# A change to a kernel

A Trainium2 kernel in Tile. Each change is traced through the code before it is run; then its result is given, and at the end why.

## The inputs

From the reference program:

~~~python
D_MODEL = 1024
BATCH = 1
SEQ = 256
DEPTH = 2
DEC_BATCH = 1
DEC_SEQ = 1024
PAST_LEN = 256
GRID_W = 64
POOL_WINDOWS = (2, 4, 8, 16)
N_POOL_GROUPS = len(POOL_WINDOWS)
POOL_WIDTH = D_MODEL // 4
POOL_GROUP = POOL_WIDTH // N_POOL_GROUPS
ATTN_WIDTH = D_MODEL // 2
N_HEADS = 4
V_DIM = ATTN_WIDTH // N_HEADS
QK_DIM = V_DIM // 2
Q_BLOCK = 128
ROPE_BASE = 10000.0
ROPE_AXIS_DIM = QK_DIM // 2
CHUNK = 128
SGU_WIDTH = D_MODEL // 4
SGU_GROUPS = 4
SGU_GROUP_DIM = SGU_WIDTH // SGU_GROUPS
QK_WIDTH = N_HEADS * 2 * QK_DIM
IN_WIDTH = POOL_WIDTH + 2 * QK_WIDTH + ATTN_WIDTH + 2 * SGU_WIDTH
MIX_WIDTH = POOL_WIDTH + ATTN_WIDTH + SGU_WIDTH
SPLITS = (POOL_WIDTH, POOL_WIDTH + QK_WIDTH, POOL_WIDTH + 2 * QK_WIDTH,
          POOL_WIDTH + 2 * QK_WIDTH + ATTN_WIDTH)
D_FF = -(-8 * D_MODEL // (3 * 256)) * 256
N_MOD = 6
EPS = 1e-6
kernel_name = "hybrid_pool_diffattn_sgu_prefix_dit_step"
~~~

The reference program's inputs, by name, type and shape:

~~~text
x_prompt: float32 [1, 256, 1024]
x_sample: float32 [1, 1024, 1024]
cache_k: float32 [1, 2, 256, 4, 128]
cache_v: float32 [1, 2, 256, 4, 128]
c: float32 [1, 1024]
c_ctx: float32 [1024]
norm1_g: float32 [2, 1024]
w_ada: float32 [2, 1024, 6144]
b_ada: float32 [2, 6144]
w_in: float32 [2, 1024, 2304]
w_pool: float32 [2, 4, 64, 64]
pool_scale: float32 [2, 256]
lam_q1: float32 [2, 64]
lam_k1: float32 [2, 64]
lam_q2: float32 [2, 64]
lam_k2: float32 [2, 64]
subln_g: float32 [2, 128]
sgu_norm_g: float32 [2, 256]
w_sgu: float32 [2, 4, 128, 128]
b_sgu: float32 [2, 4, 128]
w_out: float32 [2, 1024, 1024]
norm2_g: float32 [2, 1024]
w_ffn_in: float32 [2, 1024, 5632]
w_ffn_out: float32 [2, 2816, 1024]
final_g: float32 [1024]
~~~

## The kernel

This version passes the check below. Parts that the changes do not touch are left out, as marked.

~~~python
import math
from contextlib import ExitStack
import numpy as np
import concourse.bass as bass
import concourse.bacc as bacc
import concourse.tile as tile
from concourse import mybir
from concourse.bass_utils import run_bass_kernel_spmd
F32 = mybir.dt.float32
F32R = mybir.dt.float32r
AF = mybir.ActivationFunctionType
ALU = mybir.AluOpType
AX = mybir.AxisListType
PSUM = bass.MemoryType.PSUM
DRAM = bass.MemoryType.DRAM
P = 128
D = 1024
KD = D // P
DEPTH = 2
SEQ = 256
DEC = 1024
T = SEQ + DEC
PAST = 256
NH = 4
DFF = 2816
NF = DFF // P
NKEY = PAST + DEC
GRID_W = 64
EPS = 1e-6
CH = ((0, 256), (256, 512), (768, 512))
COND = (0, 1, 1)
WINDOWS = (2, 4, 8, 16)
PADW = 8 + SEQ + 8 + DEC + 8
PADO = (8, 8 + SEQ + 8, 8 + SEQ + 8 + 512)
SWAP = [(i + 16) % 32 for i in range(32)]
C_N1, C_N2, C_NF = 0, 16, 32
C_ADA, C_PS, C_SUB, C_BS = 40, 136, 140, 142
C_IW, C_RT = 150, 152
NCOL = 152 + 2 * 16
def build(tc, d):
    nc = tc.nc
    V, S, G, PE = nc.vector, nc.scalar, nc.gpsimd, nc.tensor
    top = ExitStack()
    cp = top.enter_context(tc.tile_pool(name="cp", bufs=1))
    sm = top.enter_context(tc.tile_pool(name="sm", bufs=2))
    wp = top.enter_context(tc.tile_pool(name="wp", bufs=1))
    actp = top.enter_context(tc.tile_pool(name="actp", bufs=1))
    psb = top.enter_context(tc.tile_pool(name="psb", bufs=2, space=PSUM))
    dr = top.enter_context(tc.tile_pool(name="dr", bufs=1, space=DRAM))
    top.enter_context(tc.manual_schedule(engines={mybir.EngineType.PE}))
    uid = [0]
    def nm(s):
        uid[0] += 1
        return f"{s}_{uid[0]}"
    def opened(stack, name, **kw):
        return stack.enter_context(tc.tile_pool(name=nm(name), bufs=1, reuse_waits="tile", **kw))
    def psum(tag="b", pool=None):
        return (pool or psb).tile([P, 512], F32, tag=tag, name=nm("ps"))
    condr = cp.tile([P, KD, 2], F32, name="condr")
    nc.sync.dma_start(condr, d["condT"])
    cols = cp.tile([P, NCOL], F32, name="cols")
    nc.scalar.dma_start(cols, d["cols"])
    ident = cp.tile([P, P], F32, name="ident")
    nc.scalar.dma_start(ident, d["ident"])
    misc = cp.tile([P, 10], F32, name="misc")
# ... lines 66 to 72 left out
    mods = [cp.tile([P, 48, 2], F32, name=f"mod{l}") for l in range(DEPTH)]
    A1 = [cp.tile([P, KD, 2], F32, name=f"A1_{l}") for l in range(DEPTH)]
    A2 = [cp.tile([P, KD, 2], F32, name=f"A2_{l}") for l in range(DEPTH)]
    KS = [dr.tile([2, NH, P, SEQ + NKEY], F32R, name=f"KS{l}") for l in range(DEPTH)]
    QS = [dr.tile([2, NH, P, T], F32R, name=f"QS{l}") for l in range(DEPTH)]
    VS = [dr.tile([T, NH * P], F32, name=f"VS{l}") for l in range(DEPTH)]
    MS = [dr.tile([2, 4, P, T], F32R, name=f"MS{l}") for l in range(DEPTH)]
    XS = dr.tile([D, T], F32, name="XS")
    def ld(dst, src):
        nc.sync.dma_start(dst.bitcast(F32), src.bitcast(F32))
    def raw_slab(src):
        raw = wp.tile([P, 1024], F32, tag="raw", bufs=2, name=nm("raw"))
        nc.sync.dma_start(raw, src)
        return raw
    def split(hi, lo, src):
        S.copy(hi, src)
        V.tensor_sub(lo, src, hi.bitcast(F32))
    def load_w(src):
        raw = raw_slab(src)
        w = wp.tile([P, 2, 1024], F32R, tag="w", bufs=4, name=nm("w"))
        split(w[:, 0], w[:, 1], raw)
        return w
    def mm3(ps, ops):
        n = 3 * len(ops)
        i = 0
        for wh, wl, xh, xl in ops:
            for a, b in ((wl, xh), (wh, xl), (wh, xh)):
                PE.matmul(ps, lhsT=a, rhs=b, start=(i == 0), stop=(i == n - 1))
                i += 1
    def wslice(w, k):
        return w[:, 0, k * P:(k + 1) * P], w[:, 1, k * P:(k + 1) * P]
    def proj(ps, w, h):
        mm3(ps, [wslice(w, k) + (h[:, 0, k], h[:, 1, k]) for k in range(KD)])
    def act_tiles(nme):
        return [actp.tile([P, 2, KD, n], F32R, tag=f"act{c}", name=nm(nme))
                for c, (t0, n) in enumerate(CH)]
    def rsqrt(r, t, v, eps, eps_col):
        S.activation(r, v, AF.Sqrt, bias=eps_col)
        V.reciprocal(r, r)
        V.scalar_tensor_tensor(t, in0=v, scalar=eps, in1=r, op0=ALU.add, op1=ALU.mult)
        V.scalar_tensor_tensor(t, in0=t, scalar=-0.5, in1=r, op0=ALU.mult, op1=ALU.mult)
        V.scalar_tensor_tensor(r, in0=t, scalar=1.5, in1=r, op0=ALU.add, op1=ALU.mult)
    scond = cp.tile([P, KD, 32], F32, name="scond")
    V.memset(scond, 0.0)
    S.activation(scond[:, :, 0:2], condr, AF.Silu)
    def ada_first(pool):
        ps = psum()
        for k in range(KD):
            for u in range(2):
                wt = pool.tile([P, 1024], F32, tag="adaw", bufs=5, name=nm("adaw"))
# ... lines 123 to 127 left out
        row = pool.tile([P, 512], F32, tag="nt", bufs=2, name=nm("adar"))
        S.copy(row, ps)
        pt = psb.tile([P, 4, 4, 32], F32, tag="b", name=nm("adat"))
# ... lines 131 to 136 left out
    def ada_cond(pool):
        condb = pool.tile([P, 2, D], F32, name=nm("condb"))
        nc.gpsimd.dma_start(condb, d["cond"].partition_broadcast(P))
        S.activation(condb, condb, AF.Silu)
        return condb
    def ada_row(l, j, condb, pool, tag):
        wt = raw_slab(d["w_adaT"][l, j])
        junk = pool.tile([P, 512], F32, tag=tag, bufs=2, name=nm("adaj"))
        for q in range(2):
            acc = cols[:, C_ADA + l * 48 + j:C_ADA + l * 48 + j + 1]
            for u in range(2):
                o = mods[l][:, j, q:q + 1]
                V.tensor_tensor_reduce(
                    out=junk, in0=wt[:, u * 512:(u + 1) * 512], in1=condb[:, q, u * 512:(u + 1) * 512],
                    scale=1.0, scalar=acc, op0=ALU.mult, op1=ALU.add, accum_out=o)
                acc = o
    def gain(dst, l, col, g0):
        for q in range(2):
            V.scalar_tensor_tensor(
                dst[:, :, q], in0=mods[l][:, g0:g0 + KD, q], scalar=1.0,
                in1=cols[:, col:col + KD], op0=ALU.add, op1=ALU.mult)
    class Norm:
        def __init__(self, pool, acc, x, c):
            self.pool, self.x, self.c, self.n = pool, x, c, CH[c][1]
            self.acc = acc
        def sq(self, k, eng):
            if k == 0:
                S.activation(self.acc, self.x[:, 0], AF.Square)
            else:
                t = self.pool.tile([P, 512], F32, tag="nt", bufs=2, name=nm("nsq"))[:, :self.n]
                S.activation(t, self.x[:, k], AF.Square)
                eng.tensor_add(self.acc, self.acc, t)
        def sqs(self):
            for k in range(KD):
                self.sq(k, V if k % 2 else G)
        def stat(self):
            nt = self.n // P
            st = psb.tile([P, 4, 2], F32, tag="b", name=nm("nst"))
            for i in range(nt):
                PE.matmul(st[:, i], lhsT=self.acc[:, i * P:(i + 1) * P], rhs=ones_d, start=True, stop=True)
            self.rs = sm.tile([P, 4], F32, tag="nrs", name=nm("nrs"))
            t = sm.tile([P, 4], F32, tag="nrt", name=nm("nrt"))
            rsqrt(self.rs[:, :nt], t[:, :nt], st[:, :nt, 0], EPS, epst)
        def rows(self):
            self.rb = psum()[:, :self.n]
            for i in range(self.n // P):
                PE.transpose(self.rb[:, i * P:(i + 1) * P], self.rs[:, i:i + 1].to_broadcast([P, P]), ident)
        def mod(self, h, l, Ag, sh0):
            self.rows()
            q = COND[self.c]
            for k in range(KD):
                t = self.pool.tile([P, 512], F32, tag="nt", bufs=2, name=nm("nt"))[:, :self.n]
                V.scalar_tensor_tensor(t, in0=self.x[:, k], scalar=Ag[l][:, k, q:q + 1], in1=self.rb,
                                       op0=ALU.mult, op1=ALU.mult)
                sh = mods[l][:, sh0 + k, q:q + 1]
                S.activation(h[:, 0, k], t, AF.Identity, bias=sh)
                V.scalar_tensor_tensor(h[:, 1, k], in0=t, scalar=sh, in1=h[:, 0, k].bitcast(F32),
                                       op0=ALU.add, op1=ALU.subtract)
    def norms(pool, xs, bufs=3):
        acc = pool.tile([P, 2, T], F32, tag="ft", bufs=bufs, name=nm("nacc"))
        return [Norm(pool, acc[:, 0, t0:t0 + n], xs[c], c) for c, (t0, n) in enumerate(CH)]
    def lam_setup(pool, l):
        lamv = pool.tile([P, 320], F32, tag="wsr", name=nm("lamv"))
        nc.gpsimd.dma_start(lamv[:, :256], d["lamv"][l].partition_broadcast(P))
        e = sm.tile([P, 2], F32, tag="le", name=nm("le"))
        for i in range(2):
            b = 2 * i * 64
            V.tensor_tensor_reduce(out=lamv[:, 256:], in0=lamv[:, b:b + 64], in1=lamv[:, b + 64:b + 128],
                                   scale=1.0, scalar=0.0, op0=ALU.mult, op1=ALU.add,
                                   accum_out=e[:, i:i + 1])
        S.activation(e, e, AF.Exp)
        li = 0.8 - 0.6 * math.exp(-0.3 * l)
        t = sm.tile([P, 1], F32, tag="lt", name=nm("lt"))
        V.tensor_sub(t, e[:, 0:1], e[:, 1:2])
        V.tensor_scalar(nlam[l], t, li, -1.0, op0=ALU.add, op1=ALU.mult)
        V.tensor_scalar_mul(subg[l], cols[:, C_SUB + l:C_SUB + l + 1], 1.0 - li)
    def scores(ps, kb, aq, m, q0, nkey):
        for o in range(0, nkey, 512):
            n = min(512, nkey - o)
            for p in range(2):
                PE.matmul(ps[:, o:o + n], lhsT=aq[:, m, q0:q0 + P], rhs=kb[m][1 - p][:, o:o + n],
                          start=(p == 0), stop=(p == 1))
    def row_max(ps, st, m, nkey):
        V.reduce_max(st[:, m:m + 1], ps[:, :nkey], axis=AX.X, negate=True)
    def row_exp(E, ps, st, m, nkey):
        S.activation(E, ps[:, :nkey], AF.Exp, bias=st[:, m:m + 1], accum_out=st[:, 2 + m:3 + m])
    def combine(l, E, st):
        c = sm.tile([P, 2], F32, tag="ac", name=nm("ac"))
        V.reciprocal(c[:, 0:1], st[:, 3:4])
        V.scalar_tensor_tensor(c[:, 1:2], in0=st[:, 2:3], scalar=nlam[l], in1=c[:, 0:1],
                               op0=ALU.mult, op1=ALU.mult)
        V.scalar_tensor_tensor(E[0], in0=E[1], scalar=c[:, 1:2], in1=E[0], op0=ALU.mult, op1=ALU.add)
    def flip(pool, E, b, nb, bufs=3):
        tp = psum()
        for i in range(nb):
            PE.transpose(tp[:, i * P:(i + 1) * P], E[0][:, (b + i) * P:(b + i + 1) * P], ident)
        pt = pool.tile([P, 512], F32, tag="pt", bufs=bufs, name=nm("pt"))
        S.copy(pt[:, :nb * P], tp[:, :nb * P])
        return pt
    def weigh(o, pt, vt, b, nb, nk):
        for i in range(nb):
            PE.matmul(o[:, :P], lhsT=vt(b + i), rhs=pt[:, i * P:(i + 1) * P],
                      start=(b + i == 0), stop=(b + i == nk - 1))
    def out_stat(pool, o, s1, var, bufs=2):
        ps = psb.tile([P, 8, 2], F32, tag="b", name=nm("ost"))
        for b in range(2):
            sq = pool.tile([P, 512], F32, tag="oy", bufs=bufs, name=nm("osq"))
            S.activation(sq, o[:, b * 512:(b + 1) * 512], AF.Square)
            for i in range(4):
                PE.matmul(ps[:, 4 * b + i], lhsT=sq[:, i * P:(i + 1) * P], rhs=ones_e,
                          start=True, stop=True)
        V.tensor_mul(var, s1, s1)
        V.scalar_tensor_tensor(var, in0=var, scalar=EPS, in1=ps[:, :, 0], op0=ALU.mult, op1=ALU.add)
    def out_norm(l, y, o, r):
        rb = psum()
        for i in range(4):
            PE.transpose(rb[:, i * P:(i + 1) * P], r[:, i:i + 1].to_broadcast([P, P]), ident)
        V.scalar_tensor_tensor(y, in0=o, scalar=subg[l], in1=rb, op0=ALU.mult, op1=ALU.mult)
    def load_x(pools, src):
        out = []
        for c, (t0, n) in enumerate(CH):
            x = pools[c].tile([P, KD, n], F32, name=nm("x"))
            out.append((x, lambda x=x, t0=t0, n=n: nc.sync.dma_start(
                x, src[:, t0:t0 + n].rearrange("(k p) t -> p k t", p=P))))
        return [o[0] for o in out], [o[1] for o in out]
# ... lines 262 to 269 left out
    gain(A1[0], 0, C_N1, KD)
    ns[0].stat()
    ns[0].mod(hs[0], 0, A1, 0)
    uvw = [load_w(d["w_vuv"][0, 1, j]) for j in range(4)]
# ... lines 274 to 278 left out
    for l in range(DEPTH):
# ... lines 280 to 282 left out
        def apsum():
            return pa.tile([P, 512], F32, tag="a", bufs=6, name=nm("pa"))
        def token_mm(w, c, i):
            ps = apsum()
            mm3(ps, [(hs[c][:, 0, k, i * P:(i + 1) * P], hs[c][:, 1, k, i * P:(i + 1) * P],
                      w[k // 2][:, 0, (k % 2) * 512:(k % 2 + 1) * 512],
                      w[k // 2][:, 1, (k % 2) * 512:(k % 2 + 1) * 512]) for k in range(KD)])
            return ps
        def hook():
            if hooks:
                hooks.pop(0)()
                if not hooks:
                    xp.close()
        uv = {}
        order = [(c, i) for c in range(2) for i in range(CH[c][1] // P)]
# ... lines 298 to 308 left out
        rows = list(range(2 * KD, 4 * KD)) if l == 0 else []
        def ada_some(n):
            for _ in range(min(n, len(rows))):
                ada_row(0, rows.pop(0), condb, ap, "vt")
        sgg = gp.tile([P, 256], F32, name=nm("sgg"))
        nc.gpsimd.dma_start(sgg, d["sgu_g"][l].partition_broadcast(P))
        wsr = gp.tile([P, 4, P], F32, tag="wsr", name=nm("wsr"))
        nc.gpsimd.dma_start(wsr, d["w_sgu"][l])
        wsg = gp.tile([P, 2, 4, P], F32R, name=nm("wsg"))
        split(wsg[:, 0], wsg[:, 1], wsr)
        def stage(c, j, hl):
            t0, n = CH[c]
            for i in range(2):
                nc.gpsimd.dma_start(MS[l][i, j, :, t0:t0 + n], hl[:, i])
        gl, vn, vh = {}, {}, {}
        def uv_tile(c, i):
            if i == 0:
                gl[c] = gp.tile([P, 4, 512], F32, tag="gl", bufs=2, name=nm("gl"))
            ps = uv.pop((c, i)) if (c, i) in uv else token_mm(uvw, c, i)
            S.activation(gl[c][:, i], ps, AF.Gelu_apprx_tanh)
        def sgu_norm(c):
            nt = CH[c][1] // P
            g = gl[c]
            mv = sm.tile([P, 4, 2], F32, tag="smv", name=nm("smv"))
            for i in range(nt):
                bs = sm.tile([P, 6], F32, tag="sbs", name=nm("sbs"))
                V.bn_stats(bs, g[:, i, 256:512])
                V.bn_aggr(mv[:, i], bs)
            rs = sm.tile([P, 4], F32, tag="srs", name=nm("srs"))
            rt = sm.tile([P, 4], F32, tag="srt", name=nm("srt"))
            rsqrt(rs[:, :nt], rt[:, :nt], mv[:, :nt, 1], EPS, epst)
            vn[c] = gp.tile([P, 4, 256], F32, tag="vn", name=nm("vn"))
            for i in range(nt):
                V.tensor_scalar(vn[c][:, i], g[:, i, 256:512], mv[:, i, 0:1], rs[:, i:i + 1],
                                op0=ALU.subtract, op1=ALU.mult)
                G.tensor_mul(vn[c][:, i], vn[c][:, i], sgg)
            vh[c] = gp.tile([P, 2, 4, 256], F32R, tag="vh", name=nm("vh"))
            split(vh[c][:, 0, :nt], vh[c][:, 1, :nt], vn[c][:, :nt])
        def sgu_mix(c):
            nt = CH[c][1] // P
            for g in range(4):
                gs = slice(g * 64, (g + 1) * 64)
                ps = apsum().rearrange("p (a b) -> p a b", b=64)[:, :nt]
                mm3(ps, [(wsg[:, 0, g], wsg[:, 1, g], vh[c][:, 0, :nt, gs], vh[c][:, 1, :nt, gs])])
                V.scalar_tensor_tensor(vn[c][:, :nt, gs], in0=ps,
                                       scalar=cols[:, C_BS + l * 4 + g:C_BS + l * 4 + g + 1],
                                       in1=gl[c][:, :nt, gs], op0=ALU.add, op1=ALU.mult)
        def sgu_out(c):
            n = CH[c][1]
            for j in range(2):
                ps = apsum()
                for i in range(n // P):
                    PE.transpose(ps[:, i * P:(i + 1) * P], vn[c][:, i, j * P:(j + 1) * P], ident)
                ev = ap.tile([P, 2, 512], F32R, tag="ev", bufs=2, name=nm("ev"))[:, :, :n]
                split(ev[:, 0], ev[:, 1], ps[:, :n])
                stage(c, 2 + j, ev)
        px, psa, psb_ = {}, {}, {}
        def pool_proj(j, w, c):
            if c == 0:
                px[j] = pp.tile([P, PADW], F32, tag="xpd", name=nm("xpd"))
                G.memset(px[j], 0.0)
            ps = apsum()[:, :CH[c][1]]
            proj(ps, w, hs[c])
            S.copy(px[j][:, PADO[c]:PADO[c] + CH[c][1]], ps)
        halves = (slice(0, 64), slice(64, 128))
        def pool_sums(j):
            x = px[j]
            sa = psa[j] = pp.tile([P, PADW], F32, tag="sa", name=nm("sa"))
            sb = psb_[j] = pp.tile([P, PADW], F32, tag="sb", name=nm("sb"))
            V.tensor_add(sa[:, 1:PADW], x[:, 0:PADW - 1], x[:, 1:PADW])
            if j == 0:
                V.tensor_add(sb[64:, 2:PADW - 1], sa[64:, 1:PADW - 2], sa[64:, 3:PADW])
            else:
                V.tensor_add(sb[:, 2:PADW - 1], sa[:, 1:PADW - 2], sa[:, 3:PADW])
                V.tensor_add(sa[:, 4:PADW - 3], sb[:, 2:PADW - 5], sb[:, 6:PADW - 1])
                V.tensor_add(sb[64:, 8:PADW - 7], sa[64:, 4:PADW - 11], sa[64:, 12:PADW - 3])
            for half, s in zip(halves, (sa, sb)):
                rt = C_RT + j * 16
                for lo_, ln in ((PADO[0], SEQ), (PADO[1], DEC)):
                    V.tensor_mul(s[half, lo_:lo_ + 8], s[half, lo_:lo_ + 8], cols[half, rt:rt + 8])
                    V.tensor_mul(s[half, lo_ + ln - 8:lo_ + ln], s[half, lo_ + ln - 8:lo_ + ln],
                                 cols[half, rt + 8:rt + 16])
                V.scalar_tensor_tensor(s[half, 8:PADW - 8], in0=s[half, 8:PADW - 8],
                                       scalar=cols[half, C_IW + j:C_IW + j + 1],
                                       in1=x[half, 8:PADW - 8], op0=ALU.mult, op1=ALU.subtract)
        def pool_out(j, c):
            n = CH[c][1]
            scl = cols[:, C_PS + l * 2 + j:C_PS + l * 2 + j + 1]
            hl = ap.tile([P, 2, 512], F32R, tag="ev", bufs=2, name=nm("ph"))[:, :, :n]
            for half, s in zip(halves, (psa[j], psb_[j])):
                split(hl[half, 0], hl[half, 1], s[half, PADO[c]:PADO[c] + n])
            def fin():
                ps = apsum()[:, :n]
                mm3(ps, [(wpl[:, 0, j], wpl[:, 1, j], hl[:, 0], hl[:, 1])])
                ev = ap.tile([P, 2, 512], F32R, tag="ev", bufs=2, name=nm("ev"))[:, :, :n]
                S.mul(ev[:, 0], ps, scl)
                V.scalar_tensor_tensor(ev[:, 1], in0=ps, scalar=scl, in1=ev[:, 0].bitcast(F32),
                                       op0=ALU.mult, op1=ALU.subtract)
                stage(c, j, ev)
            return fin
        for i in range(2):
            uv_tile(0, i)
        sgu_norm(0)
        uv_tile(1, 0)
        uv_tile(1, 1)
        sgu_mix(0)
        uv_tile(1, 2)
        sgu_out(0)
        uv_tile(1, 3)
        ada_some(2)
        lam_setup(gp, l)
        wpr = gp.tile([P, 2, P], F32, tag="wsr", name=nm("wpr"))
        nc.gpsimd.dma_start(wpr, d["w_pool"][l])
        wpl = gp.tile([P, 2, 2, P], F32R, name=nm("wpl"))
        split(wpl[:, 0], wpl[:, 1], wpr)
        sgu_norm(1)
        uv_tile(2, 0)
        uv_tile(2, 1)
        sgu_mix(1)
        uv_tile(2, 2)
        sgu_out(1)
        uv_tile(2, 3)
        ada_some(2)
        sgu_norm(2)
        w = load_w(d["w_in"][l, 0])
        pool_proj(0, w, 0)
        pool_proj(0, w, 1)
        sgu_mix(2)
        pool_proj(0, w, 2)
        sgu_out(2)
        pool_sums(0)
        for h in range(NH):
            ckr = gp.tile([P, PAST], F32, tag="wsr", name=nm("ckr"))
            nc.gpsimd.dma_start(ckr, d["ckT"][l, h])
            ckh = gp.tile([P, 2, PAST], F32R, tag="ckh", name=nm("ckh"))
            split(ckh[:, 0], ckh[:, 1], ckr)
            for i in range(2):
                nc.gpsimd.dma_start(KS[l][i, h, :, SEQ:SEQ + PAST], ckh[:, i])
        w = load_w(d["w_in"][l, 1])
        fins = [pool_out(0, c) for c in range(1)]
        for c in range(3):
            pool_proj(1, w, c)
            fins.pop(0)()
            if c < 2:
                fins.append(pool_out(0, c + 1))
        pool_sums(1)
        ada_some(2)
        vw = [load_w(d["w_vuv"][l, 0, j]) for j in range(4)]
        nt_done = 0
        for c, (t0, n) in enumerate(CH):
            for i in range(n // P):
                ps = token_mm(vw, c, i)
                vt = ap.tile([P, 512], F32, tag="vt", bufs=2, name=nm("vt"))
                S.copy(vt, ps)
                nc.gpsimd.dma_start(VS[l][t0 + i * P:t0 + (i + 1) * P], vt)
                if c == 0:
                    nc.gpsimd.dma_start(d["nv"][l, i * P:(i + 1) * P], vt)
                if 3 <= nt_done < 6:
                    pool_out(1, nt_done - 3)()
                nt_done += 1
                ada_some(1)
        ada_some(len(rows))
        cs.close()
        sub.close()
# ... lines 473 to 475 left out
        cos = qp.tile([P, DEC], F32, name=nm("cos"))
        nc.sync.dma_start(cos, d["cos"])
        sin = qp.tile([P, DEC], F32, name=nm("sin"))
        nc.sync.dma_start(sin, d["sin"])
        def qk_evict(ps, h, c, isq):
            t0, n = CH[c]
            sc = 0.125 if isq else 1.0
            ev = ap.tile([P, 2, 512], F32R, tag="ev", bufs=2, name=nm("ev"))[:, :, :n]
            if c == 0:
                if not isq:
                    kr = ap.tile([P, 512], F32, tag="vt", bufs=2, name=nm("kr"))[:, :n]
                    S.copy(kr, ps)
                    nc.gpsimd.dma_start(d["nk"][l, h], kr)
                src = ps
            else:
                o = t0 - SEQ
                src = qp.tile([P, 512], F32, tag="qc", bufs=2, name=nm("qc"))
                V.tensor_mul(src, ps, cos[:, o:o + n])
                sh = qp.tile([P, 512], F32, tag="qs", bufs=2, name=nm("qs"))
                V.stream_shuffle(sh, ps, mask=SWAP)
                V.tensor_mul(sh, sh, sin[:, o:o + n])
                V.tensor_add(src, src, sh)
            S.mul(ev[:, 0], src, sc)
            V.scalar_tensor_tensor(ev[:, 1], in0=src, scalar=sc, in1=ev[:, 0].bitcast(F32),
                                   op0=ALU.mult, op1=ALU.subtract)
            for i in range(2):
                if isq:
                    nc.gpsimd.dma_start(QS[l][i, h, :, t0:t0 + n], ev[:, i])
                else:
                    k0 = 0 if c == 0 else PAST + t0
                    nc.gpsimd.dma_start(KS[l][i, h, :, k0:k0 + n], ev[:, i])
        def load_kb(pool, h, k0, n, tag, bufs):
            kb = []
            for m in range(2):
                row = []
                for i in range(2):
                    t = pool.tile([P, n], F32R, tag=tag, bufs=bufs, name=nm("kb"))
                    for r in range(2):
                        ld(t[r * 64:(r + 1) * 64], KS[l][i, h, m * 64:(m + 1) * 64, k0:k0 + n])
                    row.append(t)
                kb.append(row)
            return kb
        def load_q(h, t0):
            aq = kp.tile([P, 2, 256], F32R, tag="aq", bufs=2, name=nm("aq"))
            for m in range(2):
                for i in range(2):
                    ld(aq[i * 64:(i + 1) * 64, m], QS[l][i, h, m * 64:(m + 1) * 64, t0:t0 + 256])
            return aq
        o_ctx = op.tile([P, 1024], F32, tag="o", name=nm("o"))
        st_ctx = op.tile([P, 8, 4], F32, tag="st", name=nm("st"))
        var = op.tile([P, 2, NH, 8], F32, tag="var", name=nm("var"))
        rinv = op.tile([P, 2, NH, 8], F32, tag="rinv", name=nm("rinv"))
        def ctx_scores(h):
            kb = load_kb(qp, h, 0, SEQ, "kbp", 8)
            aq = load_q(h, 0)
            vp = qp.tile([P, 2, P], F32, tag="vp", bufs=2, name=nm("vp"))
            nc.sync.dma_start(vp, VS[l][0:SEQ, h * P:(h + 1) * P].rearrange("(a p) e -> p a e", p=P))
            Es = []
            for i in range(2):
                Et = qp.tile([P, 2, SEQ], F32, tag="E", bufs=3, name=nm("E"))
                E = [Et[:, m] for m in range(2)]
# ... lines 537 to 546 left out
        def ctx_pv(h, Es, vp):
            for i in range(2):
                pt = flip(qp, Es[i], 0, 2, 2)
                o = psum()
                weigh(o, pt, lambda a: vp[:, a], 0, 2, 2)
                q = 2 * h + i
                V.tensor_copy(o_ctx[:, q * P:(q + 1) * P], o[:, :P])
        def ctx_out(b):
            out_norm(l, o_ctx[:, b * 512:(b + 1) * 512], o_ctx[:, b * 512:(b + 1) * 512],
                     rinv[:, 0, 0, b * 4:b * 4 + 4])
        for isq in (False, True):
            ws = [load_w(d["w_in"][l, 2 + (0 if isq else 4) + h]) for h in range(NH)]
            pend = None
            for c, (t0, n) in enumerate(CH):
                for h in range(NH):
                    ps = apsum()[:, :n]
                    proj(ps, ws[h], hs[c])
                    qk_evict(ps, h, c, isq)
                    if isq and c == 1:
                        if h:
                            ctx_pv(h - 1, *pend)
                        pend = ctx_scores(h)
                    if isq and c == 2:
                        if h == 0:
                            ctx_pv(NH - 1, *pend)
                        if h == 1:
                            out_stat(qp, o_ctx, st_ctx[:, :, 2], var[:, 0, 0], 1)
                            t = sm.tile([P, 8], F32, tag="ort", name=nm("ort"))
# ... lines 575 to 579 left out
        bo = opened(ab, "bo")
        ph = ExitStack()
        bp = opened(ph, "bp")
        sps = opened(ph, "sps", space=PSUM)
        mix = act_tiles("mix")
# ... lines 585 to 587 left out
        var_s = var[:, 1]
        o_all = []
        man = ExitStack()
        man.enter_context(tc.manual_schedule())
        tiles = {}
        def tile_pv(j, stg):
            h, E, vt, o, st, i, nu = tiles[j]
            vg = lambda a: vt[a // 5][:, a % 5]
            if stg == "t0":
                nu["p0"] = flip(bp, E, 0, 4)
            if stg == "t1":
                nu["p1"] = flip(bp, E, 4, 4)
            if stg == "v0":
                nu["o"] = psum()
                weigh(nu["o"], nu["p0"], vg, 0, 4, 10)
            if stg == "t2":
                nu["p2"] = flip(bp, E, 8, 2)
            if stg == "v1":
                weigh(nu["o"], nu["p1"], vg, 4, 4, 10)
            if stg == "v2":
                weigh(nu["o"], nu["p2"], vg, 8, 2, 10)
                V.tensor_copy(o[:, i * P:(i + 1) * P], nu["o"][:, :P])
                if i == 7:
                    out_stat(bo, o, st[:, :, 2], var_s[:, h])
                del tiles[j]
        NQ = 8 * NH
        for j in range(NQ + 3):
            if j < NQ:
                h, i = divmod(j, 8)
                if i == 0:
                    kb = load_kb(kp, h, SEQ, NKEY, "kb", 5)
                    aq = load_q(h, SEQ)
                    vt = [bp.tile([P, 5, P], F32, tag="vt", bufs=3, name=nm("vt")) for _ in range(2)]
                    hc = slice(h * P, (h + 1) * P)
                    nc.sync.dma_start(vt[0][:, :2], d["cv"][l, :, hc].rearrange("(a p) e -> p a e", p=P))
                    nc.sync.dma_start(vt[0][:, 2:], VS[l][SEQ:SEQ + 3 * P, hc].rearrange("(a p) e -> p a e", p=P))
                    nc.sync.dma_start(vt[1], VS[l][SEQ + 3 * P:, hc].rearrange("(a p) e -> p a e", p=P))
                    o = bo.tile([P, 1024], F32, tag="o", bufs=NH - 1, name=nm("o")) if h < NH - 1 else \
                        op.tile([P, 1024], F32, tag="o", name=nm("o"))
                    st = bo.tile([P, 8, 4], F32, tag="st", bufs=2, name=nm("st"))
                    o_all.append(o)
                    if h == 0:
                        if True:
                            for c, (t0, n) in enumerate(CH):
                                for x in range(2):
                                    for y in range(4):
                                        ld(mix[c][:, x, (0, 1, 6, 7)[y]], MS[l][x, y, :, t0:t0 + n])
                elif i % 2 == 0:
                    aq = load_q(h, SEQ + i * P)
                E = [bp.tile([P, NKEY], F32, tag="E0", bufs=3, name=nm("E")), None]
                tiles[j] = (h, E, vt, o, st, i, {})
                S0 = sps.tile([P, 1536], F32, tag="S0", name=nm("S0"))
                scores(S0, kb, aq, 0, (i % 2) * P, NKEY)
                row_max(S0, st[:, i], 0, NKEY)
            if 0 <= j - 1 < NQ:
                pE, pst, pS1 = prev
                pE[1] = bp.tile([P, NKEY], F32, tag="E1", name=nm("E"))
                row_exp(pE[1], pS1, pst, 1, NKEY)
            if 0 <= j - 2 < NQ:
                tile_pv(j - 2, "t0")
            if 0 <= j - 3 < NQ:
                tile_pv(j - 3, "v2")
            if 0 <= j - 2 < NQ:
                tile_pv(j - 2, "t1")
            if j < NQ:
                row_exp(E[0], S0, st[:, i], 0, NKEY)
            if 0 <= j - 1 < NQ:
                combine(l, prev[0], prev[1])
            if j < NQ:
                S1 = sps.tile([P, 1536], F32, tag="S1", name=nm("S1"))
                scores(S1, kb, aq, 1, (i % 2) * P, NKEY)
                row_max(S1, st[:, i], 1, NKEY)
            if 0 <= j - 2 < NQ:
                for stg in ("v0", "t2", "v1"):
                    tile_pv(j - 2, stg)
            if j < NQ:
                prev = (E, st[:, i], S1)
# ... lines 665 to 673 left out
        def fpsum(n):
            return fps.tile([P, 512], F32, tag="f", bufs=6, name=nm("f"))[:, :n]
        def add_x(c, m, ps, g0):
            V.scalar_tensor_tensor(xs[c][:, m], in0=ps, scalar=mods[l][:, g0 + m, COND[c]:COND[c] + 1],
                                   in1=xs[c][:, m], op0=ALU.mult, op1=ALU.add)
        def w_out(c, m, w):
            ps = fpsum(CH[c][1])
            proj(ps, w, mix[c])
            add_x(c, m, ps, 2 * KD)
        ot = bo.tile([P, NH, 8], F32, tag="ot", name=nm("ot"))
        rsqrt(rinv[:, 1], ot, var_s, 0.0, zerot)
        def mix_out(c, h):
            b = c - 1
            y = bo.tile([P, 512], F32, tag="oy", bufs=2, name=nm("oy"))
            out_norm(l, y, o_all[h][:, b * 512:(b + 1) * 512], rinv[:, 1, h, b * 4:b * 4 + 4])
            split(mix[c][:, 0, 2 + h], mix[c][:, 1, 2 + h], y)
        ws = [load_w(d["w_out"][l, m]) for m in range(4)]
        for m in range(4):
            w_out(0, m, ws[m])
            mix_out(1 + m // 2, 2 * (m % 2))
            mix_out(1 + m // 2, 2 * (m % 2) + 1)
# ... lines 695 to 697 left out
        if l == 0:
            condb = ada_cond(opened(xp, "cb", side="right"))
            rows2 = [(0, j) for j in range(4 * KD, 6 * KD)] + [(1, j) for j in range(6 * KD)]
        def ada_next(n):
            for _ in range(min(n, len(rows2))):
                ada_row(*rows2.pop(0), condb, fp, "nt")
        for c in (1, 2):
            for m in range(4):
                w_out(c, m, ws[m])
                ada_next(1)
        ws = [load_w(d["w_out"][l, 4 + m]) for m in range(4)]
        ns = norms(fp, xs)
        h2 = act_tiles("h2")
        for c in range(3):
            for m in range(4):
                w_out(c, 4 + m, ws[m])
                if c == 0:
                    ns[c].sq(m, G)
                    ada_next(2)
                    if m == 3:
                        ns[c].sq(4, G)
                else:
                    ns[c].sq(2 * m, G)
                    ns[c].sq(2 * m + 1, V)
# ... lines 722 to 728 left out
                    if m == 2:
                        ns[c - 1].mod(h2[c - 1], l, A2, 3 * KD)
        hooks = [ns[2].stat, lambda: ns[2].mod(h2[2], l, A2, 3 * KD)]
        def gate_up(f, hooks=()):
            wg = load_w(d["w_fi"][l, f, 0])
            wu = load_w(d["w_fi"][l, f, 1])
            ft = fp.tile([P, 2, T], F32R, tag="ft", bufs=3, name=nm("ft"))
            for c, (t0, n) in enumerate(CH):
                pg = fpsum(n)
                proj(pg, wg, h2[c])
                pu = fpsum(n)
                proj(pu, wu, h2[c])
                sg = fp.tile([P, 512], F32, tag="nt", bufs=2, name=nm("sg"))[:, :n]
                S.activation(sg, pg, AF.Silu)
                V.tensor_mul(sg, sg, pu)
                split(ft[:, 0, t0:t0 + n], ft[:, 1, t0:t0 + n], sg)
                if hooks:
                    hooks.pop(0)()
            ada_next(3)
            return ft
        def ffn_out(f0, fts):
            ws = [load_w(d["w_fo"][l, (f0 + i) * P:(f0 + i + 1) * P]) for i in range(2)]
            last = f0 == NF - 2
            order = [(c, m) for c in range(3) for m in range(KD)] if last else \
                    [(c, m) for m in range(KD) for c in range(3)]
            if last:
                nn = norms(fp, xs)
                hn = act_tiles("h1") if l + 1 < DEPTH else None
            for c, m in order:
                t0, n = CH[c]
                ps = fpsum(n)
                mm3(ps, [wslice(ws[i], m) + (fts[i][:, 0, t0:t0 + n], fts[i][:, 1, t0:t0 + n])
                         for i in range(2)])
                add_x(c, m, ps, 5 * KD)
                if last:
                    nn[c].sq(m, V if m % 2 else G)
                    if c and m == 2:
                        nn[c - 1].stat()
                    if c and m == 4:
                        finish(nn[c - 1], hn)
            return (nn, hn) if last else None
        def finish(n, hn, l=l, fp=fp):
            t0, w = CH[n.c]
            if l + 1 < DEPTH:
                nc.gpsimd.dma_start(XS[:, t0:t0 + w].rearrange("(k p) t -> p k t", p=P), n.x)
                n.mod(hn[n.c], l + 1, A1, 0)
                return
            n.rows()
            for k in range(KD):
                t = fp.tile([P, 512], F32, tag="nt", bufs=2, name=nm("yo"))[:, :w]
                V.scalar_tensor_tensor(t, in0=n.x[:, k], scalar=cols[:, C_NF + k:C_NF + k + 1], in1=n.rb,
                                       op0=ALU.mult, op1=ALU.mult)
                nc.sync.dma_start(d["yT"][k * P:(k + 1) * P, t0:t0 + w], t)
# ... lines 782 to 790 left out
        nn, hn = ffn_out(NF - 2, fts)
        fs.close()
        if l + 1 < DEPTH:
            hs = hn
            uvw = [load_w(d["w_vuv"][l + 1, 1, j]) for j in range(4)]
            hooks = [nn[2].stat, lambda f=finish, n=nn[2], h=hn: f(n, h)]
        else:
            nn[2].stat()
            finish(nn[2], None)
            xp.close()
    top.close()
def rope_tables():
    n_rows = DEC // GRID_W
    rows = np.repeat(np.arange(n_rows), GRID_W).astype(np.float32)
    colsv = np.tile(np.arange(GRID_W), n_rows).astype(np.float32)
    inv = (1.0 / (10000.0 ** (np.arange(0, 32, 2, dtype=np.float32) / 32))).astype(np.float32)
    cos = np.zeros((P, DEC), np.float32)
    sin = np.zeros((P, DEC), np.float32)
    for p in range(P):
        r = p % 64
        pos = rows if r < 32 else colsv
        a = (pos * inv[r % 16]).astype(np.float32)
        cos[p] = np.cos(a)
        sin[p] = np.sin(a) * (-1.0 if (r % 32) < 16 else 1.0)
    return cos, sin
def pool_consts():
    iw = np.zeros((P, 2), np.float32)
    rt = np.zeros((P, 2, 16), np.float32)
    t = np.arange(SEQ)
    for g, w in enumerate(WINDOWS):
        cnt = np.clip(t + w - w // 2, 0, SEQ) - np.clip(t - w // 2, 0, SEQ)
        j, o = g // 2, (g % 2) * 64
        iw[o:o + 64, j] = 1.0 / w
        rt[o:o + 64, j, :8] = w / cnt[:8]
        rt[o:o + 64, j, 8:] = w / cnt[-8:]
    return iw, rt
# ... lines 827 to 835 left out
    def kt(w):
        w = w.reshape(DEPTH, KD, P, -1, P)
        return f(w.transpose(0, 3, 2, 1, 4).reshape(DEPTH, -1, P, D))
# ... lines 839 to 873 left out
OUTS = {"yT": (D, T), "nk": (DEPTH, NH, P, SEQ), "nv": (DEPTH, SEQ, NH * P)}
def kernel(**inputs):
# ... lines 876 to 878 left out
    for k, v in arrays.items():
        d[k] = nc.dram_tensor(k, v.shape, F32, kind="ExternalInput").ap()
    for k, s in OUTS.items():
        d[k] = nc.dram_tensor(k, s, F32, kind="ExternalOutput").ap()
# ... lines 883 to 892 left out
~~~

## The check

Each version is built for the chip and then run in the instruction-level simulator with its race detector on. The run must end, and the outputs must be finite and agree with the reference within bounds. A version can fail by a data race, a semaphore race, a deadlock, NaN or inf, wrong values, a read of memory that it has not written, or a refusal by the build. The simulator fills memory that was never written with NaN and refuses most reads of bytes that still belong to an earlier tile. Tile gives a tile its slot at its first write; tiles of one tag take their slots in the order in which the code first writes them, while other ready work may be reordered; a deadlock over slots is found when the kernel is built.

## Change 1, to the kernel above

~~~diff
--- before.py
+++ after.py
@@ -87,11 +87,28 @@
     def split(hi, lo, src):
         S.copy(hi, src)
         V.tensor_sub(lo, src, hi.bitcast(F32))
-    def load_w(src):
-        raw = raw_slab(src)
-        w = wp.tile([P, 2, 1024], F32R, tag="w", bufs=4, name=nm("w"))
-        split(w[:, 0], w[:, 1], raw)
-        return w
+    queue, ready = [], []
+    def want(l):
+        queue.extend(d["w_vuv"][l, 1, j] for j in range(4))
+        queue.extend(d["w_in"][l, j] for j in range(2))
+        queue.extend(d["w_vuv"][l, 0, j] for j in range(4))
+        queue.extend(d["w_in"][l, 6 + h] for h in range(NH))
+        queue.extend(d["w_in"][l, 2 + h] for h in range(NH))
+        queue.extend(d["w_out"][l, m] for m in range(8))
+        for f in range(NF + 1):
+            if f < NF:
+                queue.extend(d["w_fi"][l, f, i] for i in range(2))
+            if f >= 2 and f % 2 == 0:
+                queue.extend(d["w_fo"][l, (f - 2 + i) * P:(f - 1 + i) * P] for i in range(2))
+    def load_w(n, ahead=2):
+        while queue and len(ready) < n + ahead:
+            raw = raw_slab(queue.pop(0))
+            w = wp.tile([P, 2, 1024], F32R, tag="w", bufs=4, name=nm("w"))
+            split(w[:, 0], w[:, 1], raw)
+            ready.append(w)
+        return [ready.pop(0) for _ in range(n)]
+    for l in range(DEPTH):
+        want(l)
     def mm3(ps, ops):
         n = 3 * len(ops)
         i = 0
@@ -210,8 +227,10 @@
         V.tensor_sub(t, e[:, 0:1], e[:, 1:2])
         V.tensor_scalar(nlam[l], t, li, -1.0, op0=ALU.add, op1=ALU.mult)
         V.tensor_scalar_mul(subg[l], cols[:, C_SUB + l:C_SUB + l + 1], 1.0 - li)
-    def scores(ps, kb, aq, m, q0, nkey):
+    def scores(ps, kb, aq, m, q0, nkey, mid=None):
         for o in range(0, nkey, 512):
+            if o == 1024 and mid:
+                mid()
             n = min(512, nkey - o)
             for p in range(2):
                 PE.matmul(ps[:, o:o + n], lhsT=aq[:, m, q0:q0 + P], rhs=kb[m][1 - p][:, o:o + n],
@@ -270,7 +289,7 @@
     gain(A1[0], 0, C_N1, KD)
     ns[0].stat()
     ns[0].mod(hs[0], 0, A1, 0)
-    uvw = [load_w(d["w_vuv"][0, 1, j]) for j in range(4)]
+    uvw = load_w(4, 0)
     go[1]()
     go[2]()
     ns[1].sqs()
@@ -409,34 +428,34 @@
         for i in range(2):
             uv_tile(0, i)
         sgu_norm(0)
-        uv_tile(1, 0)
-        uv_tile(1, 1)
-        sgu_mix(0)
-        uv_tile(1, 2)
-        sgu_out(0)
-        uv_tile(1, 3)
-        ada_some(2)
+        for i in range(4):
+            uv_tile(1, i)
         lam_setup(gp, l)
         wpr = gp.tile([P, 2, P], F32, tag="wsr", name=nm("wpr"))
         nc.gpsimd.dma_start(wpr, d["w_pool"][l])
         wpl = gp.tile([P, 2, 2, P], F32R, name=nm("wpl"))
         split(wpl[:, 0], wpl[:, 1], wpr)
-        sgu_norm(1)
+        sgu_mix(0)
         uv_tile(2, 0)
         uv_tile(2, 1)
+        sgu_out(0)
+        sgu_norm(1)
+        uv_tile(2, 2)
+        uv_tile(2, 3)
         sgu_mix(1)
-        uv_tile(2, 2)
-        sgu_out(1)
-        uv_tile(2, 3)
-        ada_some(2)
-        sgu_norm(2)
-        w = load_w(d["w_in"][l, 0])
+        w = load_w(1)[0]
         pool_proj(0, w, 0)
         pool_proj(0, w, 1)
+        sgu_out(1)
+        sgu_norm(2)
+        pool_proj(0, w, 2)
+        pool_sums(0)
+        ada_some(1)
+        w = load_w(1)[0]
+        pool_proj(1, w, 0)
+        pool_proj(1, w, 1)
         sgu_mix(2)
-        pool_proj(0, w, 2)
-        sgu_out(2)
-        pool_sums(0)
+        ada_some(1)
         for h in range(NH):
             ckr = gp.tile([P, PAST], F32, tag="wsr", name=nm("ckr"))
             nc.gpsimd.dma_start(ckr, d["ckT"][l, h])
@@ -444,16 +463,9 @@
             split(ckh[:, 0], ckh[:, 1], ckr)
             for i in range(2):
                 nc.gpsimd.dma_start(KS[l][i, h, :, SEQ:SEQ + PAST], ckh[:, i])
-        w = load_w(d["w_in"][l, 1])
-        fins = [pool_out(0, c) for c in range(1)]
-        for c in range(3):
-            pool_proj(1, w, c)
-            fins.pop(0)()
-            if c < 2:
-                fins.append(pool_out(0, c + 1))
-        pool_sums(1)
-        ada_some(2)
-        vw = [load_w(d["w_vuv"][l, 0, j]) for j in range(4)]
+        pool_proj(1, w, 2)
+        sgu_out(2)
+        vw = load_w(4)
         nt_done = 0
         for c, (t0, n) in enumerate(CH):
             for i in range(n // P):
@@ -463,8 +475,18 @@
                 nc.gpsimd.dma_start(VS[l][t0 + i * P:t0 + (i + 1) * P], vt)
                 if c == 0:
                     nc.gpsimd.dma_start(d["nv"][l, i * P:(i + 1) * P], vt)
-                if 3 <= nt_done < 6:
-                    pool_out(1, nt_done - 3)()
+                if nt_done < 6:
+                    if nt_done >= 1 and nt_done <= 3:
+                        fin()
+                    if nt_done < 3:
+                        fin = pool_out(0, nt_done)
+                    if nt_done == 3:
+                        pool_sums(1)
+                if nt_done >= 6:
+                    if nt_done >= 7:
+                        fin()
+                    if nt_done < 9:
+                        fin = pool_out(1, nt_done - 6)
                 nt_done += 1
                 ada_some(1)
         ada_some(len(rows))
@@ -555,7 +577,7 @@
             out_norm(l, o_ctx[:, b * 512:(b + 1) * 512], o_ctx[:, b * 512:(b + 1) * 512],
                      rinv[:, 0, 0, b * 4:b * 4 + 4])
         for isq in (False, True):
-            ws = [load_w(d["w_in"][l, 2 + (0 if isq else 4) + h]) for h in range(NH)]
+            ws = load_w(4, 0 if isq else 2)
             pend = None
             for c, (t0, n) in enumerate(CH):
                 for h in range(NH):
@@ -590,33 +612,54 @@
         man = ExitStack()
         man.enter_context(tc.manual_schedule())
         tiles = {}
-        def tile_pv(j, stg):
-            h, E, vt, o, st, i, nu = tiles[j]
-            vg = lambda a: vt[a // 5][:, a % 5]
-            if stg == "t0":
-                nu["p0"] = flip(bp, E, 0, 4)
-            if stg == "t1":
-                nu["p1"] = flip(bp, E, 4, 4)
-            if stg == "v0":
-                nu["o"] = psum()
-                weigh(nu["o"], nu["p0"], vg, 0, 4, 10)
-            if stg == "t2":
-                nu["p2"] = flip(bp, E, 8, 2)
-            if stg == "v1":
-                weigh(nu["o"], nu["p1"], vg, 4, 4, 10)
-            if stg == "v2":
-                weigh(nu["o"], nu["p2"], vg, 8, 2, 10)
-                V.tensor_copy(o[:, i * P:(i + 1) * P], nu["o"][:, :P])
+        def piece(j, stg):
+            if j not in tiles:
+                return
+            T_ = tiles[j]
+            vg = lambda a: T_["vt"][a // 5][:, a % 5]
+            i, st = T_["i"], T_["st"][:, T_["i"]]
+            if stg[0] == "t":
+                b = int(stg[1])
+                T_["tp", b] = psum()
+                for x in range(min(4, 10 - 4 * b)):
+                    PE.transpose(T_["tp", b][:, x * P:(x + 1) * P],
+                                 T_["E"][0][:, (4 * b + x) * P:(4 * b + x + 1) * P], ident)
+            elif stg[0] == "c" and stg != "comb":
+                b = int(stg[1])
+                n = min(4, 10 - 4 * b) * P
+                T_["pt", b] = bp.tile([P, 512], F32, tag="pt", bufs=3, name=nm("pt"))
+                S.copy(T_["pt", b][:, :n], T_["tp", b][:, :n])
+            elif stg[0] == "v":
+                b = int(stg[1])
+                if b == 0:
+                    T_["po"] = psum()
+                weigh(T_["po"], T_["pt", b], vg, 4 * b, min(4, 10 - 4 * b), 10)
+            elif stg == "out":
+                S.copy(T_["o"][:, i * P:(i + 1) * P], T_["po"][:, :P])
                 if i == 7:
-                    out_stat(bo, o, st[:, :, 2], var_s[:, h])
+                    out_stat(bo, T_["o"], T_["st"][:, :, 2], var_s[:, T_["h"]])
                 del tiles[j]
+            elif stg[0] == "s":
+                m = int(stg[1])
+                T_["S", m] = sps.tile([P, 1536], F32, tag=stg, name=nm("S"))
+                scores(T_["S", m], T_["kb"], T_["aq"], m, (i % 2) * P, NKEY,
+                       (lambda: piece(j - 2, "t1")) if m == 1 else None)
+            elif stg[0] == "m":
+                row_max(T_["S", int(stg[1])], st, int(stg[1]), NKEY)
+            elif stg[0] == "e":
+                m = int(stg[1])
+                T_["E"].append(bp.tile([P, NKEY], F32, tag=f"E{m}", bufs=3 - 2 * m, name=nm("E")))
+                row_exp(T_["E"][m], T_["S", m], st, m, NKEY)
+            elif stg == "comb":
+                combine(l, T_["E"], st)
         NQ = 8 * NH
+        mix_ld = [(c, y) for c in range(3) for y in range(4)]
         for j in range(NQ + 3):
             if j < NQ:
                 h, i = divmod(j, 8)
                 if i == 0:
+                    aq = load_q(h, SEQ)
                     kb = load_kb(kp, h, SEQ, NKEY, "kb", 5)
-                    aq = load_q(h, SEQ)
                     vt = [bp.tile([P, 5, P], F32, tag="vt", bufs=3, name=nm("vt")) for _ in range(2)]
                     hc = slice(h * P, (h + 1) * P)
                     nc.sync.dma_start(vt[0][:, :2], d["cv"][l, :, hc].rearrange("(a p) e -> p a e", p=P))
@@ -626,42 +669,34 @@
                         op.tile([P, 1024], F32, tag="o", name=nm("o"))
                     st = bo.tile([P, 8, 4], F32, tag="st", bufs=2, name=nm("st"))
                     o_all.append(o)
-                    if h == 0:
-                        if True:
-                            for c, (t0, n) in enumerate(CH):
-                                for x in range(2):
-                                    for y in range(4):
-                                        ld(mix[c][:, x, (0, 1, 6, 7)[y]], MS[l][x, y, :, t0:t0 + n])
                 elif i % 2 == 0:
                     aq = load_q(h, SEQ + i * P)
-                E = [bp.tile([P, NKEY], F32, tag="E0", bufs=3, name=nm("E")), None]
-                tiles[j] = (h, E, vt, o, st, i, {})
-                S0 = sps.tile([P, 1536], F32, tag="S0", name=nm("S0"))
-                scores(S0, kb, aq, 0, (i % 2) * P, NKEY)
-                row_max(S0, st[:, i], 0, NKEY)
-            if 0 <= j - 1 < NQ:
-                pE, pst, pS1 = prev
-                pE[1] = bp.tile([P, NKEY], F32, tag="E1", name=nm("E"))
-                row_exp(pE[1], pS1, pst, 1, NKEY)
-            if 0 <= j - 2 < NQ:
-                tile_pv(j - 2, "t0")
-            if 0 <= j - 3 < NQ:
-                tile_pv(j - 3, "v2")
-            if 0 <= j - 2 < NQ:
-                tile_pv(j - 2, "t1")
+                elif j > 1 and mix_ld:
+                    for _ in range(2):
+                        c, y = mix_ld.pop(0)
+                        t0, n = CH[c]
+                        for x in range(2):
+                            ld(mix[c][:, x, (0, 1, 6, 7)[y]], MS[l][x, y, :, t0:t0 + n])
+                tiles[j] = dict(h=h, i=i, kb=kb, aq=aq, vt=vt, o=o, st=st, E=[])
+            piece(j, "s0")
+            piece(j, "m0")
+            piece(j - 1, "e1")
+            piece(j - 3, "v2")
+            piece(j - 3, "out")
+            piece(j - 2, "t0")
+            piece(j - 2, "c0")
+            piece(j - 1, "comb")
             if j < NQ:
-                row_exp(E[0], S0, st[:, i], 0, NKEY)
-            if 0 <= j - 1 < NQ:
-                combine(l, prev[0], prev[1])
-            if j < NQ:
-                S1 = sps.tile([P, 1536], F32, tag="S1", name=nm("S1"))
-                scores(S1, kb, aq, 1, (i % 2) * P, NKEY)
-                row_max(S1, st[:, i], 1, NKEY)
-            if 0 <= j - 2 < NQ:
-                for stg in ("v0", "t2", "v1"):
-                    tile_pv(j - 2, stg)
-            if j < NQ:
-                prev = (E, st[:, i], S1)
+                piece(j, "s1")
+            else:
+                piece(j - 2, "t1")
+            piece(j - 2, "c1")
+            piece(j, "e0")
+            piece(j, "m1")
+            piece(j - 2, "v0")
+            piece(j - 2, "t2")
+            piece(j - 2, "c2")
+            piece(j - 2, "v1")
         man.close()
         ph.close()
         kx.close()
@@ -687,7 +722,7 @@
             y = bo.tile([P, 512], F32, tag="oy", bufs=2, name=nm("oy"))
             out_norm(l, y, o_all[h][:, b * 512:(b + 1) * 512], rinv[:, 1, h, b * 4:b * 4 + 4])
             split(mix[c][:, 0, 2 + h], mix[c][:, 1, 2 + h], y)
-        ws = [load_w(d["w_out"][l, m]) for m in range(4)]
+        ws = load_w(4)
         for m in range(4):
             w_out(0, m, ws[m])
             mix_out(1 + m // 2, 2 * (m % 2))
@@ -705,7 +740,7 @@
             for m in range(4):
                 w_out(c, m, ws[m])
                 ada_next(1)
-        ws = [load_w(d["w_out"][l, 4 + m]) for m in range(4)]
+        ws = load_w(4)
         ns = norms(fp, xs)
         h2 = act_tiles("h2")
         for c in range(3):
@@ -713,7 +748,6 @@
                 w_out(c, 4 + m, ws[m])
                 if c == 0:
                     ns[c].sq(m, G)
-                    ada_next(2)
                     if m == 3:
                         ns[c].sq(4, G)
                 else:
@@ -730,8 +764,7 @@
                         ns[c - 1].mod(h2[c - 1], l, A2, 3 * KD)
         hooks = [ns[2].stat, lambda: ns[2].mod(h2[2], l, A2, 3 * KD)]
         def gate_up(f, hooks=()):
-            wg = load_w(d["w_fi"][l, f, 0])
-            wu = load_w(d["w_fi"][l, f, 1])
+            wg, wu = load_w(2)
             ft = fp.tile([P, 2, T], F32R, tag="ft", bufs=3, name=nm("ft"))
             for c, (t0, n) in enumerate(CH):
                 pg = fpsum(n)
@@ -744,12 +777,13 @@
                 split(ft[:, 0, t0:t0 + n], ft[:, 1, t0:t0 + n], sg)
                 if hooks:
                     hooks.pop(0)()
-            ada_next(3)
+                ada_next(1)
             return ft
         def ffn_out(f0, fts):
-            ws = [load_w(d["w_fo"][l, (f0 + i) * P:(f0 + i + 1) * P]) for i in range(2)]
+            ws = load_w(2)
             last = f0 == NF - 2
-            order = [(c, m) for c in range(3) for m in range(KD)] if last else \
+            seq = (0, 1, 2) if l + 1 < DEPTH else (1, 2, 0)
+            order = [(c, m) for c in seq for m in range(KD)] if last else \
                     [(c, m) for m in range(KD) for c in range(3)]
             if last:
                 nn = norms(fp, xs)
@@ -762,10 +796,10 @@
                 add_x(c, m, ps, 5 * KD)
                 if last:
                     nn[c].sq(m, V if m % 2 else G)
-                    if c and m == 2:
-                        nn[c - 1].stat()
-                    if c and m == 4:
-                        finish(nn[c - 1], hn)
+                    if c != seq[0] and m == 2:
+                        nn[seq[seq.index(c) - 1]].stat()
+                    if c != seq[0] and m == 4:
+                        finish(nn[seq[seq.index(c) - 1]], hn)
             return (nn, hn) if last else None
         def finish(n, hn, l=l, fp=fp):
             t0, w = CH[n.c]
@@ -792,11 +826,11 @@
         fs.close()
         if l + 1 < DEPTH:
             hs = hn
-            uvw = [load_w(d["w_vuv"][l + 1, 1, j]) for j in range(4)]
+            uvw = load_w(4, 0)
             hooks = [nn[2].stat, lambda f=finish, n=nn[2], h=hn: f(n, h)]
         else:
-            nn[2].stat()
-            finish(nn[2], None)
+            nn[0].stat()
+            finish(nn[0], None)
             xp.close()
     top.close()
 def rope_tables():
~~~

### Trace

1. The hunks, in order.
   - `load_w` becomes a queue (`want`, `queue`, `ready`) with look-ahead `ahead=2`. It touches tags `raw` (2 slots) and `w` (4 slots).
   - `scores` gains `mid`, called at `o == 1024`.
   - `uvw = load_w(4, 0)`.
   - The SGU/pool part is reordered: tags `gl`, `vn`, `vh`, `wsr`, `xpd`, `sa`, `sb`, and PSUM tag `a`.
   - `pool_out` moves into the V loop: tags `ev`, `vt`, `a`.
   - Q/K loads become `load_w(4, 0 if isq else 2)`.
   - Attention becomes `piece`: tags `b`, `pt`, `s0`, `s1`, `E0`, `E1`. The mix loads are spread over tiles by `mix_ld`.
   - `w_out`, `gate_up` and `ffn_out` use `load_w`, and `ada_next` moves.
   - The last norm order becomes `seq = (1, 2, 0)`, with the tail on `nn[0]`.

2. Does the queue hand out the right slabs? `want(l)` lists uv 4, w_in 0 and 1, v 4, w_in 6..9, w_in 2..5, w_out 8, then the FFN. Consumers take 4, 1, 1, 4, 4 (not isq, formerly offset 2+4=6), 4 (isq, offset 2), 4, 4, then pairs. In the FFN, f=2 queues fi 2 followed by fo 0,1, and f=11 and f=22 follow the same pattern: f=22 is not below NF=22, so it adds only fo 20,21. The `ffn_out` call sites but the last are left out, so where they fall is not checked. The printed consumers agree with the queue.

3. The `w` slots, run by hand for layer 0. `load_w(4, 0)` puts uv0..3 in slots 0..3. `load_w(1)` runs while `len(ready) < 3`, so it loads i0, i1, v0 into slots 0, 1, 2. The last readers of uv0..3 are in `uv_tile(2, 3)`, which stands above that call, so these slots free. The second `load_w(1)` starts with 2 ready and loads v1 into slot 3. `vw = load_w(4)` starts with 2 ready and must reach 6. It loads v2 (slot 0, after `pool_proj(0, w, 2)`), v3 (slot 1, after `pool_proj(1, w, 2)`), k0 (slot 2, held by v0) and k1 (slot 3, held by v1). All readers of v0 and v1 come later, in `ps = token_mm(vw, c, i)`.

4. Is that wait harmful by itself? `split` for k0 runs on ScalarE and VectorE, while `manual_schedule` names only PE at this point. Work that is not ready may therefore be passed by ready work, so the k0 split can be put off until after the ten `token_mm` calls. PE first needs k0 in the K projection. If nothing else hangs on k0, this closes. The question is what sits behind k0 in another tag.

5. Tag `raw`: each slab is held from its DMA until its split has read it. The order of first writes is ..., raw(v2), raw(v3), raw(k0), raw(k1), then the next user. With 2 slots, raw(k0) and raw(k1) fill both and stay until k0 and k1 obtain `w` slots. The next user comes from the V loop: `ada_some(1)` calls `ada_row(0, ..., condb, ap, "vt")`, whose first line is `wt = raw_slab(d["w_adaT"][l, j])`.

6. Are there rows left there? `rows = list(range(2 * KD, 4 * KD)) if l == 0` gives 16 entries. The printed calls before the loop are two `ada_some(1)`, so 14 remain. The first trip of the loop (nt_done 0) calls `ada_some(1)` and takes a real row. Its `wt` needs a `raw` slot, hence the k0 split, hence release of v0.

7. Could the V loop finish without that row? `junk = pool.tile(..., tag=tag, bufs=2)` has tag `vt` in pool `ap`, the same tag and pool as `vt = ap.tile([P, 512], F32, tag="vt", bufs=2, ...)`. First writes of the tag follow code order: vt(0), junk(0), vt(1), junk(1), ... The first write of junk(0) is `V.tensor_tensor_reduce(out=junk, in0=wt...)`, which needs `wt`. So the first write of vt(1), `S.copy(vt, ps)`, stands behind junk(0).

8. PSUM tag `a` has 6 slots. Token tile 0 is evacuated by vt(0). Token tile 1 and its successors keep their slots because their only reader is the `S.copy` into vt(1), vt(2) and so on. Each `fin` takes one slot and frees it through `S.mul` and the VectorE evict. Tiles 1 to 6 can fill at most six slots; tile 7 (of 0..9) has none, or something earlier in PE order has none. PE is in code order, so tiles 7..9 are never issued.

9. v0 is read by every token tile: `w[k // 2]` runs over vw[0] for k = 0, 1. It cannot be released before tile 9. The cycle is: k0 split waits for v0's release; v0 waits for `token_mm` 9; that waits for a PSUM slot; the slot waits for `S.copy(vt(1))`; that waits for junk(0); junk(0) waits for `wt`; `wt` waits for raw(k0) to be released by the k0 split. Every link is a printed line and no reordering opens it, since PE order, tag order and slot counts are fixed.

10. Did the old code avoid it? There the four v slabs were loaded with no slab ahead, and the K slabs came only after `ada_some(len(rows))`. The `raw` slots were free for ada rows throughout the loop. The cycle is new with `ahead=2`.

11. Other look-ahead calls. `load_w(4, 2)` for K puts q0 behind k0, but no ada row stands in that loop. `load_w(4)` for `w_out` leaves ada raws behind wo4 and wo5, but `add_x` frees its PSUM without using `nt` or `raw`, so PE proceeds and that closes. `gate_up` holds 2 in use plus 2 ahead, which is 4 slots.

12. Attention pieces. `E` is appended as e0 in trip j, then e1 in trip j+1, so the indices hold. Tag `b` alternates t0, t1, po, t2, with each predecessor evicted in code order by c2, `out`, c0, c1. E0 needs three tiles (j, j-1, j-2) and has three. `mix_ld` has 12 entries, two popped at j = 3, 5, 7, 9, 11, 13, so it is emptied before `w_out`. The evict `S.copy(T_["o"]...)` reads fp32 PSUM on ScalarE, which the Trainium skill's PSUM page allows.

13. SGU and pool. `gl[2]` reuses the slot of `gl[0]` after `sgu_mix(0)`. `vn` and `vh` are renewed by `sgu_norm(1)` after `sgu_out(0)`. `px[1]` is cleared after `pool_sums(0)` was issued. `pool_sums(1)` at trip 3 follows the split of `pool_out(0, 2)` at trip 2. Trips 6..8 create `pool_out(1, 0..2)` and trips 7..9 run them. These close.

14. Weighing: the only fault found is the slot cycle of step 9 through tags `raw`, `w`, `vt` and `a`. It occurs in layer 0 on every schedule and is reached when slots are assigned, before any value is computed. The forecast is a deadlock over slots, found at build.

Verdict before the run: it deadlocks (chance of passing: 4 in 100).

### Result

The version deadlocked.

~~~text
DeadlockException: Deadlock detected!
Tile w_205_1178 (needed by I-1179, InstTensorCopy from kernel.py::88) is waiting for a slot of tag 'w' of pool 'wp' (bufs=4); all of that tag's slots are held by w_154_850, w_177_1008, w_201_1168, w_203_1173.
Tile raw_211_1220 (needed by I-1221, InstDMACopy from kernel.py::85) is waiting for a slot of tag 'raw' of pool 'wp' (bufs=2); all of that tag's slots are held by raw_204_1176, raw_206_1181.
Tile pa_248_1496 (needed by I-1497, InstMatmult from kernel.py::117) is waiting for a slot of tag 'a' of pool 'pa_69' (bufs=6); all of that tag's slots are held by pa_213_1227, pa_220_1277, pa_227_1326, pa_235_1386, pa_239_1421, pa_243_1456.
If the tiles on a line above must be live at the same time, raise bufs= for their tag or give some of them another tag.
  line 917, in kernel: with tile.TileContext(nc) as tc:
~~~

## Trying a fix

Step 9 found it: w_205 is k0, raw_204 and raw_206 hold both `raw` slots, raw_211 is the first ada row of the V loop, and pa_248 is token tile 7. `vw = load_w(4)` set it off. The look-ahead must leave `raw` free while `rows` remain.

~~~diff
--- before.py
+++ after.py
@@ -466,5 +466,5 @@
         pool_proj(1, w, 2)
         sgu_out(2)
-        vw = load_w(4)
+        vw = load_w(4, 0 if rows else 2)
         nt_done = 0
         for c, (t0, n) in enumerate(CH):
~~~

With 14 rows left in layer 0, the call loads only v2 and v3, whose `w` slots are freed by earlier projections, so the ada rows find `raw` free. Layer 1 has no rows and keeps its look-ahead. The K call then loads k0 to k3, q0 and q1, with no row behind them. The risk is a hidden fault: the `w_out` look-ahead stands before `ada_next(1)`, though `add_x` should drain it, and some lines of the FFN are unseen. Chance of passing: 82 in 100.

The patched version passed the check.

The run confirms that the build ends and that the patched version passes with `vw = load_w(4, 0 if rows else 2)`; it was not run on a chip. The patch cures the fault by removing the early claim on `raw`. It gives up, in layer 0, the loading of k0 and k1 ahead of the V loop. Another place to mend is `junk`: a tag of its own would unblock the V evictions, untested. No run tested the other hunks alone.

## Why change 1 failed

The rule comes from the check's text: a tile gets its slot at its first write, and tiles of one tag are first written in code order. A slab loaded ahead while all `w` slots are held keeps its `raw` slot until a `w` slot frees. Two such slabs hold both `raw` slots, and the next user of `raw` waits as well.

Before the change, `load_w` loaded one slab per call and the K slabs were asked for after `ada_some(len(rows))`. No ada row of the V loop stood behind a slab that waited for that loop's own end.

On a chip. The build stops while the instructions are being ordered, so no program exists and nothing reaches a chip.

The trace in hindsight. Steps 3 to 9 decided it, and the message confirms four links: k0 behind the V slabs, both `raw` slots held, the ada DMA waiting, six `a` slots full. The link through tag `vt` is not in the message; it rests on the rule of first writes. Step 8 left open whether tile 7 "or something earlier" starves; the message settles it as tile 7, counting names.

Step 2 is false where it says "f=11 and f=22 follow the same pattern": `f % 2 == 0` fails for 11, so f=11 queues only its two `w_fi` slabs. The printed consumer order is unaffected.

Step 12 leaves out one tile of tag `b`: where `i == 7`, `out_stat` takes one between `out` and the next `t0`. The earlier `t2` and `po` have been evicted by then in code order, so this does not change the step's conclusion.

Step 2 said that the `ffn_out` call sites but the last are left out. Step 13 rests on a left-out line for the slot count of `pp`. The failing build said nothing of attention or the FFN; the patched version ran through both, and through the SGU and pool parts, and passed, which bears out the conclusions of steps 11 to 13 that those parts close.

To carry over. When a weight loader gains look-ahead, count the slots of its tag for slabs in use plus slabs ahead, then check which other users of the staging tag stand in code before the release, and whether their tags block the PSUM evictions that release needs.
